# A change to a kernel

A Trainium2 kernel in Tile for eight cores. Each change is traced through the code before it is run; then its result is given, and at the end why.

## The reference

~~~python
import jax, jax.numpy as jnp
from jax import lax
import numpy as np
D_MODEL = 1024
BATCH = 1
SEQ = 2048
DEPTH = 1
HG_HEADS = 8
HG_DK = 128
HG_DV = D_MODEL // HG_HEADS
HG_CHUNK = 64
RET_HEADS = 8
RET_DV = D_MODEL // RET_HEADS
RET_DK = RET_DV // 2
RET_CHUNK = 128
ROPE_BASE = 10000.0
EPS = 1e-6
HG_Q = HG_HEADS * HG_DK
HG_V = HG_HEADS * HG_DV
RET_Q = RET_HEADS * RET_DK
RET_V = RET_HEADS * RET_DV
SPLITS = [HG_Q, HG_Q, HG_V, HG_V, RET_Q, RET_Q, RET_V, RET_V, D_MODEL, D_MODEL]
D_IN = sum(SPLITS)
kernel_name = "hybrid_hgrn2_retention_gated_block"
def rms_norm(x, g):
    xf = x.astype(jnp.float32)
    y = xf * lax.rsqrt(jnp.mean(xf * xf, axis=-1, keepdims=True) + EPS)
    return (y * g.astype(jnp.float32)).astype(x.dtype)
def head_rms_norm(o, g):
    H, d = o.shape[-2], o.shape[-1]
    y = o * lax.rsqrt(jnp.mean(o * o, axis=-1, keepdims=True) + EPS)
    y = y * g.astype(jnp.float32).reshape(H, d)
    return y.reshape(o.shape[0], o.shape[1], H * d)
def rotary(t, pos):
    dk = t.shape[-1]
    inv_freq = 1.0 / (ROPE_BASE ** jnp.linspace(0.0, 1.0, dk // 2, dtype=jnp.float32))
    ang = pos.astype(jnp.float32)[:, None] * inv_freq[None, :]
    cos = jnp.cos(ang)[None, :, None, :]
    sin = jnp.sin(ang)[None, :, None, :]
    t1, t2 = t[..., : dk // 2], t[..., dk // 2:]
    return jnp.concatenate([t1 * cos - t2 * sin, t1 * sin + t2 * cos], axis=-1)
def hgrn2_chunkwise(q, fpre, v, lb):
    B, L, H, dk = q.shape
    dv = v.shape[-1]
    C = HG_CHUNK
    N = L // C
    q = jax.nn.silu(q)
    lbh = lb.astype(jnp.float32).reshape(H, dk)
    f = lbh + (1.0 - lbh) * jax.nn.sigmoid(fpre)
    k = 1.0 - f
    logf = jnp.log(f)
    def to_chunks(t):
        return t.reshape(B, N, C, H, t.shape[-1]).transpose(1, 0, 3, 2, 4)
    mask = jnp.tril(jnp.ones((C, C), dtype=bool))[:, :, None]
    def step(S, inp):
        qc, kc, lfc, vc = inp
        b = jnp.cumsum(lfc, axis=2)
        inter = jnp.einsum('bhtd,bhde->bhte', qc * jnp.exp(b), S)
        diff = b[:, :, :, None, :] - b[:, :, None, :, :]
        decay = jnp.exp(jnp.where(mask, diff, -jnp.inf))
        A = jnp.einsum('bhtsd,bhsd->bhts', qc[:, :, :, None, :] * decay, kc)
        intra = jnp.einsum('bhts,bhse->bhte', A, vc)
        b_last = b[:, :, -1:, :]
        S_new = jnp.exp(b_last[:, :, 0, :])[..., None] * S + jnp.einsum(
            'bhsd,bhse->bhde', kc * jnp.exp(b_last - b), vc)
        return S_new, inter + intra
    S0 = jnp.zeros((B, H, dk, dv), jnp.float32)
    _, o = lax.scan(step, S0, (to_chunks(q), to_chunks(k), to_chunks(logf), to_chunks(v)))
    return o.transpose(1, 0, 3, 2, 4).reshape(B, L, H, dv)
def retention_chunkwise(q, k, v):
    B, L, H, dk = q.shape
    dv = v.shape[-1]
    C = RET_CHUNK
    N = L // C
    log_gamma = jnp.log(1.0 - jnp.exp2(-5.0 - jnp.arange(H, dtype=jnp.float32)))
    k = k * (dk ** -0.5)
    qc = q.reshape(B, N, C, H, dk).transpose(0, 3, 1, 2, 4)
    kc = k.reshape(B, N, C, H, dk).transpose(0, 3, 1, 2, 4)
    vc = v.reshape(B, N, C, H, dv).transpose(0, 3, 1, 2, 4)
    idx = jnp.arange(C, dtype=jnp.float32)
    rel = idx[:, None] - idx[None, :]
    Dm = jnp.where(rel >= 0, jnp.exp(log_gamma[:, None, None] * jnp.maximum(rel, 0.0)), 0.0)
    scores = jnp.einsum('bhnid,bhnjd->bhnij', qc, kc) * Dm[:, None]
    intra = jnp.einsum('bhnij,bhnje->bhnie', scores, vc)
    zeta = jnp.exp(log_gamma[:, None] * (C - 1.0 - idx))
    chunk_state = jnp.einsum('bhnjd,bhnje->bhnde', kc * zeta[:, None, :, None], vc)
    chunk_decay = jnp.exp(log_gamma * C)[None, :, None, None]
    def step(R, s):
        return chunk_decay * R + s, R
    R0 = jnp.zeros((B, H, dk, dv), jnp.float32)
    _, R_prev = lax.scan(step, R0, chunk_state.transpose(2, 0, 1, 3, 4))
    R_prev = R_prev.transpose(1, 2, 0, 3, 4)
    xi = jnp.exp(log_gamma[:, None] * (idx + 1.0))
    cross = jnp.einsum('bhnid,bhnde->bhnie', qc * xi[:, None, :, None], R_prev)
    return (intra + cross).transpose(0, 2, 3, 1, 4).reshape(B, L, H, dv)
def setup_float32(seed: int = 0) -> dict:
    key = jax.random.key(0)
    ks = jax.random.split(key, 12)
    f32 = jnp.float32
    x = jax.random.normal(ks[0], (BATCH, SEQ, D_MODEL), f32)
    c = jax.random.normal(ks[1], (BATCH, D_MODEL), f32)
    norm_g = 1.0 + 0.05 * jax.random.normal(ks[2], (DEPTH, D_MODEL), f32)
    w_ada = 0.5 * D_MODEL ** -0.5 * jax.random.normal(ks[3], (DEPTH, D_MODEL, 3 * D_MODEL), f32)
    b_ada = 0.02 * jax.random.normal(ks[4], (DEPTH, 3 * D_MODEL), f32)
    w_in = D_MODEL ** -0.5 * jax.random.normal(ks[5], (DEPTH, D_MODEL, D_IN), f32)
    hg_lb_logits = 0.5 * jax.random.normal(ks[6], (DEPTH + 1, HG_Q), f32)
    hg_norm_g = 1.0 + 0.05 * jax.random.normal(ks[7], (DEPTH, HG_V), f32)
    ret_norm_g = 1.0 + 0.05 * jax.random.normal(ks[8], (DEPTH, RET_V), f32)
    w_out = D_MODEL ** -0.5 * jax.random.normal(ks[9], (DEPTH, D_MODEL, D_MODEL), f32)
    final_g = 1.0 + 0.05 * jax.random.normal(ks[10], (D_MODEL,), f32)
    return {"x": x, "c": c, "norm_g": norm_g, "w_ada": w_ada, "b_ada": b_ada,
            "w_in": w_in, "hg_lb_logits": hg_lb_logits, "hg_norm_g": hg_norm_g,
            "ret_norm_g": ret_norm_g, "w_out": w_out, "final_g": final_g}
def reference_float32(x, c, norm_g, w_ada, b_ada, w_in, hg_lb_logits, hg_norm_g, ret_norm_g, w_out, final_g):
    B, L, D = x.shape
    pos = jnp.arange(L, dtype=jnp.int32)
    lower_bounds = jnp.cumsum(jax.nn.softmax(hg_lb_logits.astype(jnp.float32), axis=0), axis=0)
    offsets = np.cumsum([0] + SPLITS)[1:-1].tolist()
    for layer in range(DEPTH):
        mod = jax.nn.silu(c) @ w_ada[layer] + b_ada[layer]
        shift, scale, gate = jnp.split(mod[:, None, :], 3, axis=-1)
        h = rms_norm(x, norm_g[layer]) * (1.0 + scale) + shift
        proj = h @ w_in[layer]
        (hq, hf, hi, hz, rq, rk, rv, rz, ga, gb) = jnp.split(proj, offsets, axis=-1)
        f32 = jnp.float32
        oA = hgrn2_chunkwise(hq.astype(f32).reshape(B, L, HG_HEADS, HG_DK),
                             hf.astype(f32).reshape(B, L, HG_HEADS, HG_DK),
                             hi.astype(f32).reshape(B, L, HG_HEADS, HG_DV),
                             lower_bounds[layer])
        uA = head_rms_norm(oA, hg_norm_g[layer]) * jax.nn.silu(hz.astype(f32))
        qB = rotary(rq.astype(f32).reshape(B, L, RET_HEADS, RET_DK), pos)
        kB = rotary(rk.astype(f32).reshape(B, L, RET_HEADS, RET_DK), pos)
        oB = retention_chunkwise(qB, kB, rv.astype(f32).reshape(B, L, RET_HEADS, RET_DV))
        uB = head_rms_norm(oB, ret_norm_g[layer]) * jax.nn.silu(rz.astype(f32))
        m = (jax.nn.sigmoid(ga.astype(f32)) * uA + jax.nn.sigmoid(gb.astype(f32)) * uB).astype(x.dtype)
        x = x + gate * (m @ w_out[layer])
    return rms_norm(x, final_g)
_drawn_inputs = setup_float32
def setup_float32(seed=0):
    import zlib
    import numpy as np
    out = dict(_drawn_inputs(seed))
    spreads = {}
    factors = {'norm_g': 4.096, 'b_ada': 3.833, 'hg_lb_logits': 8.0, 'hg_norm_g': 8.0, 'ret_norm_g': 8.0}
    for name, (base, spread) in spreads.items():
        noise = np.random.default_rng([zlib.crc32(name.encode()), seed]).standard_normal(out[name].shape)
        drawn = base * np.exp(spread * noise) if base else spread * noise
        out[name] = __import__('jax').numpy.asarray(drawn.astype(out[name].dtype))
    for name, factor in factors.items():
        out[name] = (out[name] * factor).astype(out[name].dtype)
    return out
def setup_inputs():
    return {k: jnp.asarray(v).astype(jnp.bfloat16) for k, v in setup_float32(0).items()}
def reference(**inputs):
    out = reference_float32(**{k: v.astype(jnp.float32) for k, v in inputs.items()})
    return jax.tree.map(lambda v: v.astype(jnp.bfloat16), out)
~~~

## The kernel

This version passes the check below.

~~~python
import numpy as np
import ml_dtypes
import concourse.bass as bass
from concourse import mybir
BF = mybir.dt.bfloat16
F32 = mybir.dt.float32
U16 = mybir.dt.uint16
A = mybir.AluOpType
AF = mybir.ActivationFunctionType
D, L, P = 1024, 2048, 128
NB, CB = 4, 4
EPS = 1e-6
GROUP = [list(range(8))]
LEVELS = (1, 2, 4, 8, 16, 32, 64)
def input_shard_spec():
    return {"c": (None, ("core_a", "core_b", "hbm")), "w_ada": (None, ("core_a", "core_b", "hbm"), None)}
def _tables():
    pos = np.arange(L, dtype=np.float64)
    inv = 1.0 / (10000.0 ** np.linspace(0.0, 1.0, 32))
    ang = pos[:, None] * inv[None, :]
    cs = np.stack([np.cos(ang), np.sin(ang)])
    cs = cs.reshape(2, 16, P, 32).transpose(2, 0, 1, 3)
    rot = np.zeros((8, P, 2, 16, 2, 32))
    gam = np.zeros((8, P, 1), np.float32)
    i = np.arange(P, dtype=np.float64)
    for h in range(8):
        g = 1.0 - 2.0 ** (-5.0 - h)
        rot[h, :, :, :, 0, :] = cs * (g ** (i + 1))[:, None, None, None]
        rot[h, :, :, :, 1, :] = cs * (g ** -(i + 1) * 64.0 ** -0.5)[:, None, None, None]
        gam[h] = g ** 128
    s = np.arange(P)[:, None]
    masks = np.zeros((P, 7 * 64 + P + P), np.uint16)
    for li, c in enumerate(LEVELS):
        t = np.array([u for u in range(P) if (u // c) % 2 == 1])[None, :]
        masks[:, li * 64:(li + 1) * 64] = (s // (2 * c) == t // (2 * c)) & ((s // c) % 2 == 0)
    masks[:, 448:448 + P] = np.eye(P)
    masks[:, 448 + P:] = s <= np.arange(P)[None, :]
    return (rot.reshape(8, P, 2048).astype(ml_dtypes.bfloat16), gam, masks,
            np.eye(P).astype(ml_dtypes.bfloat16))
def kernel(tc, ins, outs):
    nc = tc.nc
    ET = mybir.EngineType
    with tc.manual_schedule(engines={ET.PE, ET.DVE, ET.Activation, ET.Pool, ET.SP}):
        _kernel(tc, nc, ins, outs[0])
def _kernel(tc, nc, ins, out):
    V, S, G, T = nc.vector, nc.scalar, nc.gpsimd, nc.tensor
    rot_np, gam_np, mask_np, eye_np = _tables()
    rot_d = nc.inline_tensor(rot_np, name="rot_tab")
    gam_d = nc.inline_tensor(gam_np, name="gam_tab")
    mask_d = nc.inline_tensor(mask_np, name="mask_tab")
    eye_d = nc.inline_tensor(eye_np, name="eye_tab")
    with tc.sbuf_pool(name="const", bufs=1) as cp, \
            tc.sbuf_pool(name="work", bufs=2) as wp, \
            tc.psum_pool(name="psum", bufs=2) as pp:
        def ptile(tag, shape=(P, 512), dt=F32, bufs=2):
            return pp.tile(list(shape), dt, tag=tag, name=tag, bufs=bufs)
        def const(name, shape, dt=BF):
            return cp.tile(list(shape), dt, name=name)
        eye = const("eye", [P, P])
        rows = const("rows", [34, P])
        xt = [const(f"xt{j}", [P, D]) for j in range(2)]
        wada = const("wada", [P, 3 * D])
        W = const("W", [P, 8, 1152])
        wout = const("wout", [P, 8, D])
        rot = const("rot", [P, 2, 16, 64])
        gam = const("gam", [P, 1], F32)
        masks = const("masks", [P, 704], U16)
        gnrm = const("gnrm", [P, 2, P])
        fing = const("fing", [P, D])
        mhalf = const("mhalf", [P, 16], F32)
        ones = const("ones", [P, P])
        warm = const("warm", [P, 512])
        mall = const("mall", [P, 8, 16], F32)
        gall = const("gall", [P, 8, 8], F32)
        hTp = [const(f"hTp{j}", [P, 2, 8, 8, 64]) for j in range(2)]
        hT = [hTp[b // 2][:, b % 2] for b in range(NB)]
        mrecv = [const(f"mrecv{j}", [P, 8, P]) for j in range(2)]
        orecv = [const(f"orecv{j}", [P, 8, D]) for j in range(2)]
        csl32 = const("csl32", [P, 3], F32)
        csl = const("csl", [P, 1])
        ccol = const("ccol", [P, 1])
        S.dma_start(out=ccol[:], in_=ins["c"].rearrange("o p -> p o"))
        S.dma_start(out=wada[:, 0:2048], in_=ins["w_ada"][0, :, 0:2048])
        pid = nc.sync.partition_id()
        SP = nc.sync
        def load_x(j, h):
            SP.dma_start(out=xt[j][64 * h:64 * h + 64, :],
                         in_=ins["x"][0, bass.ds(pid * 64 + 512 * (2 * j + h), 64), :])
        wi = ins["w_in"][0].rearrange("(k p) n -> p k n", p=P)
        def loadw(dst, src, n):
            SP.dma_start(out=W[:, :, dst:dst + n], in_=wi[:, :, bass.ds(pid * n + src, n)])
        def hold(ap):
            V.memset(ap, 0.0)
        load_x(0, 0)
        load_x(0, 1)
        SP.dma_start(out=eye[:], in_=eye_d[:, :])
        loadw(128, 1024, 128)
        SP.dma_start(out=rows[0:24, :], in_=ins["b_ada"].rearrange("o (k p) -> (o k) p", p=P))
        SP.dma_start(out=rows[24:32, :], in_=ins["norm_g"].rearrange("o (k p) -> (o k) p", p=P))
        SP.dma_start(out=rows[32:34, :], in_=ins["hg_lb_logits"][:, bass.ds(pid * 128, 128)])
        loadw(0, 0, 128)
        loadw(256, 2048, 128)
        V.memset(warm[:], 0.0)
        V.memset(mhalf[:], -0.5)
        V.memset(ones[:], 1.0)
        S.activation(csl32[:, 2:3], mhalf[:, 0:1], AF.Sigmoid)
        def dummy(n):
            pw = ptile("st", bufs=1)
            for _ in range(n):
                T.matmul(pw[:], ones[:], warm[:], start=True, stop=True)
        dummy(6)
        S.activation(csl32[:, 0:1], ccol[:], AF.Sigmoid)
        V.tensor_tensor(csl[:], ccol[:], csl32[:, 0:1], A.mult)
        mpart = const("mpart", [P, 24], F32)
        amod = const("amod", [P, 24], F32)
        gate = const("gate", [P, D])
        snd = [const(f"snd{b}", [P, 8, 64]) for b in range(NB)]
        xsq = const("xsq", [P, D])
        xn = [const(f"xn{j}", [P, D]) for j in range(2)]
        xr = const("xr", [P, 4], F32)
        pt = ptile("tr", (P, 1024), BF, 1)
        cc_box = tc.collective(replica_groups=GROUP, sems=14, stream="all",
                               shared_outs=[mall[:], gall[:]] + hT + [t[:] for t in mrecv] + [t[:] for t in orecv])
        cc = cc_box.__enter__()
        def bcast(i, dst, src, pat, kw="repeat"):
            inc = cc.remote_dma_broadcast_einops(dst, src, remote_sem=cc.sems[i], **{kw: pat})
            cc.wait_inc(cc.sems[i], inc, acquire=[dst])
        RP, HP, AP_ = "R p f -> S p R f", "R p k f -> S p k R f", "R p S f -> S p R f"
        pm = ptile("proj")
        for n in range(16):
            T.matmul(pm[:, n:n + 1], wada[:, 128 * n:128 * n + 128], csl[:], start=True, stop=True)
        V.tensor_copy(mpart[:, 0:16], pm[:, 0:16])
        dummy(5)
        bcast(0, mall[:], mpart[:, 0:16], RP)
        Asb = [const(f"Asb{i}", [P, CB, P]) for i in range(2)]
        qkr = [const(f"qkr{i}", [P, CB, 192]) for i in range(2)]
        for i in range(2):
            G.memset(Asb[i][:], 0.0)
            G.memset(qkr[i][:], 0.0)
        def xnorm(j):
            S.activation(xsq[:], xt[j][:], AF.Square, accum_out=xr[:, j:j + 1])
            V.tensor_scalar(xr[:, j:j + 1], xr[:, j:j + 1], 1.0 / D, EPS, A.mult, A.add)
            G.tensor_tensor(xr[:, 2 + j:3 + j], xr[:, j:j + 1], mhalf[:, 0:1], A.pow)
            V.tensor_scalar(xn[j][:], xt[j][:], xr[:, 2 + j:3 + j], None, A.mult)
        def xtrans(j):
            px = ptile("lev", (P, 1024), BF)
            for k in range(8):
                T.transpose(px[:, 128 * k:128 * k + 128], xn[j][:, 128 * k:128 * k + 128], eye[:])
            return px[:].rearrange("p (k h i) -> p k h i", k=8, h=2)
        xnorm(0)
        px0 = xtrans(0)
        V.tensor_copy(snd[0][:, 0:4], px0[:, 0:4, 0, :])
        bcast(1, hT[0][:, 0:4], snd[0][:, 0:4], HP)
        S.copy(snd[0][:, 4:8], px0[:, 4:8, 0, :])
        bcast(2, hT[0][:, 4:8], snd[0][:, 4:8], HP)
        S.copy(snd[1][:], px0[:, :, 1, :])
        hold(W[0:1, 0, 384:385])
        loadw(384, 4096, 64)
        loadw(448, 4608, 64)
        loadw(512, 5120, 128)
        SP.dma_start(out=masks[:], in_=mask_d[:, :])
        load_x(1, 0)
        load_x(1, 1)
        T.transpose(pt[:, 0:34], rows[:], eye[0:34, 0:34])
        cols = const("cols", [P, 34], F32)
        V.tensor_copy(cols[:], pt[:, 0:34])
        lb = const("lb", [P, 4], F32)
        V.tensor_tensor(lb[:, 0:1], cols[:, 32:33], cols[:, 33:34], A.subtract)
        S.activation(lb[:, 1:2], lb[:, 0:1], AF.Sigmoid)
        S.activation(lb[:, 2:3], lb[:, 0:1], AF.Sigmoid, scale=-1.0)
        V.tensor_scalar(lb[:, 3:4], lb[:, 2:3], -1.0, None, A.mult)
        V.tensor_reduce(amod[:, 0:16], mall[:].rearrange("p r f -> p f r"), mybir.AxisListType.X, A.add)
        V.tensor_tensor(amod[:, 0:16], amod[:, 0:16], cols[:, 0:16], A.add)
        V.scalar_tensor_tensor(amod[:, 8:16], amod[:, 8:16], 1.0, cols[:, 24:32], A.add, A.mult)
        dummy(8)
        ofin = [const(f"ofin{j}", [P, D]) for j in range(2)]
        pending = []
        def defer(n, fn):
            pending.append([n, fn])
        def tick():
            for it in pending:
                it[0] -= 1
            ready = [it for it in pending if it[0] <= 0]
            pending[:] = [it for it in pending if it[0] > 0]
            for _, fn in ready:
                fn()
        def flush():
            while pending:
                tick()
        st = [dict() for _ in range(NB)]
        def projT(b, col):
            ps = ptile("proj")
            o4 = ps[:].rearrange("p (r i c) -> p c r i", r=2, c=CB)
            for k in range(8):
                T.matmul(o4, W[:, k, col:col + 128],
                         hT[b][:, k].rearrange("p (c r) i -> p c r i", r=2), start=(k == 0), stop=(k == 7))
                if k == 3:
                    tick()
                    yield None
            tick()
            yield ps
        def projN(b, c, lo, hi):
            ps = ptile("proj")
            for k in range(8):
                T.matmul(ps[:, 0:hi - lo], hT[b][:, k].rearrange("p r i -> p (r i)")[:, 128 * c:128 * c + 128],
                         W[:, k, lo:hi], start=(k == 0), stop=(k == 7))
                if k == 3:
                    tick()
                    yield None
            tick()
            yield ps
        def gen_qf(b):
            d = st[b]
            for ps in projT(b, 128):
                if ps is None:
                    yield
            sg = wp.tile([P, 512], F32, name="sg", bufs=1)
            S.activation(sg[:], ps[:], AF.Sigmoid)
            d["f"] = f = wp.tile([P, P, CB], F32, name="f")
            d["kk"] = kk = wp.tile([P, P, CB], BF, name="kk")
            d["Tf"] = Tf = [f[:]]
            d["Tb"] = Tb = []
            G.tensor_scalar(f[:].rearrange("p t c -> p (t c)"), sg[:], lb[:, 2:3], lb[:, 1:2], A.mult, A.add)
            n = P
            for _ in range(7):
                n //= 2
                tf = wp.tile([P, n, CB], F32, name=f"tf{n}", bufs=(2 if n == 1 else 1))
                pr = Tf[-1].rearrange("p (n two) c -> p n two c", two=2)
                G.tensor_tensor(tf[:], pr[:, :, 0, :], pr[:, :, 1, :], A.mult)
                Tf.append(tf[:])
            defer(1, lambda: V.tensor_scalar(kk[:].rearrange("p t c -> p (t c)"), sg[:], lb[:, 3:4], lb[:, 2:3], A.mult, A.add))
            def tbcopy(i):
                def go():
                    tb = wp.tile([P, P >> i, CB], BF, name=f"tb{P >> i}")
                    S.copy(tb[:], Tf[i])
                    Tb.append(tb[:])
                return go
            for i in range(7):
                defer(2 + i, tbcopy(i))
            yield
            for ps in projT(b, 0):
                if ps is None:
                    yield
            sq = wp.tile([P, 512], BF, name="sq", bufs=1)
            S.activation(sq[:], ps[:], AF.Sigmoid)
            d["q"] = q = wp.tile([P, P, CB], BF, name="q")
            defer(1, lambda: V.tensor_tensor(q[:].rearrange("p t c -> p (t c)"), ps[:], sq[:], A.mult))
            yield
        def gen_v(b):
            d = st[b]
            d["vv"] = vv = wp.tile([P, CB, 384], BF, name="vv")
            m1 = wp.tile([P, CB, 2, 2, 32], BF, name="m1", bufs=1)
            m2 = wp.tile([P, CB, 2, 2, 32], BF, name="m2", bufs=1)
            qkr_ = qkr[b % 2]
            qk = vv[:, :, 128:256].rearrange("p c (a h d) -> p c a h d", a=2, h=2)
            rv_ = qkr_[:, :, 0:128].rearrange("p c (a h d) -> p c a h d", a=2, h=2)
            def rotary(c0):
                cc = slice(c0, c0 + 2)
                for hh in range(2):
                    cs = [rot[:, w, CB * b + c0:CB * b + c0 + 2, :].rearrange("p c (a d) -> p c a d", a=2) for w in range(2)]
                    G.tensor_tensor(m1[:, cc, :, hh, :], qk[:, cc, :, hh, :], cs[0], A.mult)
                    G.tensor_tensor(m2[:, cc, :, hh, :], qk[:, cc, :, hh, :], cs[1], A.mult)
                G.tensor_tensor(rv_[:, cc, :, 0, :], m1[:, cc, :, 0, :], m2[:, cc, :, 1, :], A.subtract)
                G.tensor_tensor(rv_[:, cc, :, 1, :], m1[:, cc, :, 1, :], m2[:, cc, :, 0, :], A.add)
            for c in range(CB):
                for ps in projN(b, c, 256, 640):
                    if ps is None:
                        yield
                S.copy(vv[:, c, :], ps[:, 0:384])
                if c % 2:
                    rotary(c - 1)
                yield
        def gen_g(b):
            d = st[b]
            sz = wp.tile([P, CB, 512], BF, name="sz", bufs=1)
            zz = wp.tile([P, CB, 256], BF, name="zz", bufs=1)
            d["gg"] = gg = wp.tile([P, CB, 256], BF, name="gg")
            def mult_z(c, ps):
                return lambda: V.tensor_tensor(zz[:, c, :], ps[:, 0:256], sz[:, c, 0:256], A.mult)
            def mult_g(c):
                cc = slice(c - 1, c + 1)
                return lambda: V.tensor_tensor(gg[:, cc], zz[:, cc], sz[:, cc, 256:512], A.mult)
            for c in range(CB):
                for ps in projN(b, c, 640, 1152):
                    if ps is None:
                        yield
                S.activation(sz[:, c, :], ps[:], AF.Sigmoid)
                defer(1, mult_z(c, ps))
                if c % 2:
                    cc = slice(c - 1, c + 1)
                    G.tensor_tensor(sz[:, cc, 256:512], sz[:, cc, 256:512],
                                    gnrm[:].rearrange("p a e -> p (a e)").unsqueeze(1).to_broadcast([P, 2, 256]), A.mult)
                    defer(3, mult_g(c))
                yield
        def gen_att(b):
            d = st[b]
            q, kk, Tf, Tb, vv = d["q"], d["kk"], d["Tf"], d["Tb"], d["vv"]
            qf = q[:].rearrange("p t c -> p (t c)")
            Ab = Asb[b % 2]
            qkr_ = qkr[b % 2]
            qkT = wp.tile([P, CB, 2, P], BF, name="qkT", bufs=1)
            sc = wp.tile([P, CB, P], BF, name="sc", bufs=1)
            kt = wp.tile([P, CB, P], BF, name="kt", bufs=1)
            def ret_t():
                pq = ptile("tr", (P, 1024), BF, 1)
                for c in range(CB):
                    T.transpose(pq[:, 256 * c:256 * c + 128], qkr_[:, c, 0:128], eye[:])
                    T.transpose(pq[:, 256 * c + 128:256 * c + 256], qkr_[:, c, 64:192], eye[:])
                S.copy(qkT[:].rearrange("p c a t -> p (c a t)"), pq[:])
            def ret_s():
                pscr = ptile("lev")
                for c in range(CB):
                    T.matmul(pscr[:, 128 * c:128 * c + 128], qkT[:, c, 1, :], qkT[:, c, 0, :], start=True, stop=True)
                V.tensor_tensor(sc[:], pscr[:].rearrange("p (c t) -> p c t", c=CB),
                                masks[:, 576:704].unsqueeze(1).to_broadcast([P, CB, P]), A.mult)
            def ret_u():
                pst = ptile("st", bufs=1)
                for c in range(CB):
                    T.matmul(pst[:, 128 * c:128 * c + 128], qkr_[:, c, 64:192], vv[:, c, 256:384], start=True, stop=True)
                d["R"] = Rn = wp.tile([P, CB, P], F32, name="Rn")
                d["Rb"] = Rb = wp.tile([P, CB, P], BF, name="Rb")
                for c in range(CB):
                    prev = Rn[:, c - 1] if c else (st[b - 1]["R"][:, CB - 1] if b else None)
                    if prev is None:
                        V.tensor_copy(Rn[:, 0], pst[:, 0:128])
                    else:
                        V.scalar_tensor_tensor(Rn[:, c], prev, gam[:, 0:1], pst[:, 128 * c:128 * c + 128], A.mult, A.add)
                S.activation(Rb[:], Rn[:], AF.Copy, scale=gam[:, 0:1])
            def outs(a, lhs, vo, lhs2, key):
                po = ptile("o")
                for c in range(CB):
                    first = b == 0 and c == 0
                    T.matmul(po[:, 128 * c:128 * c + 128], lhs(c), vv[:, c, vo:vo + 128], start=True, stop=first)
                    if not first:
                        T.matmul(po[:, 128 * c:128 * c + 128], lhs2(c), d[key][:, c - 1] if c else st[b - 1][key][:, CB - 1],
                                 start=False, stop=True)
                for c in range(CB):
                    S.activation(junk[:], po[:, 128 * c:128 * c + 128], AF.Square, accum_out=ss[:, a, c:c + 1])
                G.tensor_scalar(ss[:, a], ss[:, a], 1.0 / P, EPS, A.mult, A.add)
                G.tensor_tensor(rs[:, a], ss[:, a], mhalf[:, 0:CB], A.pow)
                return po
            def gated(a, po):
                for c in range(CB):
                    V.scalar_tensor_tensor(m_[:, a, c, :], po[:, 128 * c:128 * c + 128], rs[:, a, c:c + 1],
                                           d["gg"][:, c, 128 * a:128 * a + 128], A.mult, A.mult)
            ss = wp.tile([P, 2, CB], F32, name="ss")
            rs = wp.tile([P, 2, CB], F32, name="rs")
            junk = wp.tile([P, P], BF, name="junk")
            m_ = wp.tile([P, 2, CB, P], BF, name="m_", bufs=1)
            pd = ptile("lev")
            for c in range(CB):
                T.matmul(pd[:, 128 * c:128 * c + 128], kk[:, :, c], q[:, :, c], start=True, stop=True)
            V.tensor_tensor(qf, qf, Tb[0].rearrange("p t c -> p (t c)"), A.mult)
            V.copy_predicated(Ab[:], masks[:, 448:576].unsqueeze(1).to_broadcast([P, CB, P]),
                              pd[:].rearrange("p (c t) -> p c t", c=CB))
            yield 1
            for li, c2 in enumerate(LEVELS):
                qv = q[:].rearrange("p (n two w) c -> p n two w c", two=2, w=c2)
                kv = kk[:].rearrange("p (n two w) c -> p n two w c", two=2, w=c2)
                nb = 64 // c2
                pl_ = ptile("lev")
                for c in range(CB):
                    T.matmul(pl_[:, 64 * c:64 * c + 64].rearrange("p (n w) -> p n w", w=c2),
                             kk[:, :, c], qv[:, :, 1, :, c], start=True, stop=True)
                tbv = Tb[li].rearrange("p (n two) c -> p n two c", two=2)
                for dst, src in ((qv[:, :, 1], tbv[:, :, 0, :]), (kv[:, :, 0], tbv[:, :, 1, :])):
                    V.tensor_tensor(dst, dst, src.unsqueeze(2).to_broadcast([P, nb, c2, CB]), A.mult)
                Av = Ab[:].rearrange("p c (n two w) -> p c n two w", two=2, w=c2)
                if c2 == 64 or c2 == 1:
                    ov = Av[:, :, 0, 1, :] if c2 == 64 else Av[:, :, :, 1, 0]
                    V.copy_predicated(ov, masks[:, 64 * li:64 * li + 64].unsqueeze(1).to_broadcast([P, CB, 64]),
                                      pl_[:, 0:256].rearrange("p (c t) -> p c t", c=CB))
                else:
                    V.copy_predicated(
                        Av[:, :, :, 1, :],
                        masks[:, 64 * li:64 * li + 64].rearrange("p (n w) -> p n w", w=c2).unsqueeze(1).to_broadcast([P, CB, nb, c2]),
                        pl_[:, 0:256].rearrange("p (c n w) -> p c n w", c=CB, w=c2))
                yield 1
                if li == 2:
                    ret_t()
                    yield 1
                if li == 3:
                    ret_s()
                    ret_u()
                    yield 1
                if li == 6:
                    poB = outs(1, lambda c: sc[:, c, :], 256, lambda c: qkT[:, c, 0, :], "Rb")
                    yield 1
            pk = ptile("tr", (P, 1024), BF, 1)
            for c in range(CB):
                T.transpose(pk[:, 128 * c:128 * c + 128], kk[:, :, c], eye[:])
            S.copy(kt[:].rearrange("p c d -> p (c d)"), pk[:, 0:512])
            yield 2
            pst = ptile("st", bufs=1)
            for c in range(CB):
                T.matmul(pst[:, 128 * c:128 * c + 128], kt[:, c, :], vv[:, c, 0:128], start=True, stop=True)
            d["S"] = Sn = wp.tile([P, CB, P], F32, name="Sn")
            d["Sb"] = Sb = wp.tile([P, CB, P], BF, name="Sb")
            for c in range(CB):
                prev = Sn[:, c - 1] if c else (st[b - 1]["S"][:, CB - 1] if b else None)
                if prev is None:
                    V.tensor_copy(Sn[:, 0], pst[:, 0:128])
                else:
                    V.scalar_tensor_tensor(Sn[:, c], prev, Tf[7][:, 0, c:c + 1], pst[:, 128 * c:128 * c + 128], A.mult, A.add)
            S.copy(Sb[:], Sn[:])
            yield 2
            poA = outs(0, lambda c: Ab[:, c, :], 0, lambda c: q[:, :, c], "Sb")
            yield 1
            gated(1, poB)
            yield 1
            gated(0, poA)
            V.tensor_tensor(m_[:, 0], m_[:, 0], m_[:, 1], A.add)
            yield 1.5
            pmt = ptile("tr", (P, 1024), BF, 1)
            mT = wp.tile([P, 512], BF, name="mT")
            for c in range(CB):
                T.transpose(pmt[:, 128 * c:128 * c + 128], m_[:, 0, c, :], eye[:])
            S.copy(mT[:], pmt[:, 0:512])
            mdst = mrecv[b // 2][:, :, 64 * (b % 2):64 * (b % 2) + 64]
            bcast(7 + b, mdst, mT[:].rearrange("p (s f) -> p s f", s=8), AP_, "rearrange")
            yield 0.5
        def gen_fin(blocks, sem, early=True):
            j = blocks[0] // 2
            lo, hi = 64 * (blocks[0] % 2), 64 * (blocks[-1] % 2) + 64
            of = ofin[j]
            orv = orecv[j][lo:hi]
            py = [None, None]
            yb = wp.tile([P, D], F32, name="yb", bufs=1)
            fs = wp.tile([P, 4], F32, name="fs")
            junk = wp.tile([P, 512], BF, name="fj", bufs=1)
            for hh in range(2):
                py[hh] = ptile("proj")
                T.matmul(py[hh][0:hi], eye[:, 0:hi], xt[j][:, 512 * hh:512 * hh + 512], start=True, stop=False)
                for k in range(8):
                    T.matmul(py[hh][0:hi], mrecv[j][:, k, 0:hi], wout[:, k, 512 * hh:512 * hh + 512], start=False, stop=(k == 7))
                    if k == 3:
                        tick()
                        yield
                tick()
                S.activation(junk[lo:hi], py[hh][lo:hi], AF.Square, accum_out=fs[lo:hi, hh:hh + 1])
                if early:
                    S.copy(yb[lo:hi, 512 * hh:512 * hh + 512], py[hh][lo:hi])
                yield
            V.tensor_tensor(fs[lo:hi, 2:3], fs[lo:hi, 0:1], fs[lo:hi, 1:2], A.add)
            V.tensor_scalar(fs[lo:hi, 2:3], fs[lo:hi, 2:3], 1.0 / D, EPS, A.mult, A.add)
            G.tensor_tensor(fs[lo:hi, 3:4], fs[lo:hi, 2:3], mhalf[lo:hi, 0:1], A.pow)
            for hh in range(2):
                V.scalar_tensor_tensor(of[lo:hi, 512 * hh:512 * hh + 512], yb[lo:hi, 512 * hh:512 * hh + 512] if early else py[hh][lo:hi], fs[lo:hi, 3:4],
                                       fing[lo:hi, 512 * hh:512 * hh + 512], A.mult, A.mult)
            bcast(sem, orv, of[lo:hi], RP)
            for b in blocks:
                SP.dma_start(out=out[0, 512 * b:512 * b + 512, :].rearrange("(r i) d -> i r d", i=64),
                             in_=orecv[j][64 * (b % 2):64 * (b % 2) + 64, :, :])
        def run(*gens):
            for g in gens:
                for _ in g:
                    pass
            flush()
        def chain(*gens):
            for g in gens:
                yield from g
        def merge(a, b, scale=1.0):
            acc = 0.0
            for w in a:
                acc += w * scale
                if acc < 1.0:
                    tick()
                while acc >= 1.0:
                    if next(b, tick) is tick:
                        tick()
                    acc -= 1.0
            for _ in b:
                pass
            flush()
        for k in range(8):
            if k % 3 == 2:
                S.activation(hT[0][:, k], hT[0][:, k], AF.Identity, bias=amod[:, k:k + 1], scale=amod[:, 8 + k:9 + k])
            else:
                V.tensor_scalar(hT[0][:, k], hT[0][:, k], amod[:, 8 + k:9 + k], amod[:, k:k + 1], A.mult, A.add)
        def affine(b):
            for k in range(8):
                V.tensor_scalar(snd[b][:, k, :], snd[b][:, k, :], amod[:, 8 + k:9 + k], amod[:, k:k + 1], A.mult, A.add)
            bcast(b + 2, hT[b], snd[b][:], HP)
        affine(1)
        hold(W[0:1, 0, 640:641])
        SP.dma_start(out=rot[:].rearrange("p a b c -> p (a b c)"), in_=rot_d[bass.ds(pid, 1), :, :].rearrange("o p f -> (o p) f"))
        SP.dma_start(out=gam[:], in_=gam_d[bass.ds(pid, 1), :, :].rearrange("o p f -> (o p) f"))
        loadw(640, 3072, 128)
        loadw(768, 6144, 128)
        loadw(896, 7168, 128)
        loadw(1024, 8192, 128)
        SP.dma_start(out=gnrm[:, 0, :], in_=ins["hg_norm_g"][:, bass.ds(pid * 128, 128)].to_broadcast([P, P]))
        SP.dma_start(out=gnrm[:, 1, :], in_=ins["ret_norm_g"][:, bass.ds(pid * 128, 128)].to_broadcast([P, P]))
        SP.dma_start(out=wada[:, 2048:3072], in_=ins["w_ada"][0, :, 2048:3072])
        run(chain(gen_qf(0), gen_v(0)))
        def gen_x1():
            xnorm(1)
            for _ in range(4):
                yield
            px1 = xtrans(1)
            S.copy(snd[2][:], px1[:, :, 0, :])
            S.copy(snd[3][:], px1[:, :, 1, :])
            yield
            affine(2)
            yield
            affine(3)
        def gen_gate():
            pmg = ptile("proj")
            for n in range(8):
                T.matmul(pmg[:, n:n + 1], wada[:, 2048 + 128 * n:2176 + 128 * n], csl[:], start=True, stop=True)
            V.tensor_copy(mpart[:, 16:24], pmg[:, 0:8])
            bcast(6, gall[:], mpart[:, 16:24], RP)
            SP.dma_start(out=wout[:], in_=ins["w_out"][0].rearrange("(k p) n -> p k n", p=P))
            SP.dma_start(out=fing[:], in_=ins["final_g"].rearrange("(o n) -> o n", o=1).to_broadcast([P, D]))
            for _ in range(6):
                yield
            V.tensor_reduce(amod[:, 16:24], gall[:].rearrange("p r f -> p f r"), mybir.AxisListType.X, A.add)
            V.tensor_tensor(amod[:, 16:24], amod[:, 16:24], cols[:, 16:24], A.add)
            dg = xsq[:].rearrange("p (k e) -> p k e", k=8)
            for k in range(8):
                V.tensor_scalar(dg[:, k], eye[:], amod[:, 16 + k:17 + k], None, A.mult)
            yield
            yield
            for h in range(2):
                pg = ptile("proj")
                for k in range(4):
                    T.matmul(pg[:, 128 * k:128 * k + 128], ones[:], dg[:, 4 * h + k], start=True, stop=True)
                S.copy(gate[:, 512 * h:512 * h + 512], pg[:])
                yield
        def gen_wout():
            for k in range(8):
                V.tensor_tensor(wout[:, k, :], wout[:, k, :], gate[:], A.mult)
                yield
                yield
        def both(a, b):
            for _ in a:
                next(b, None)
                yield
            for _ in b:
                yield
        merge(gen_att(0), both(chain(gen_qf(1), gen_g(0), gen_v(1)), chain(gen_x1(), gen_gate())))
        merge(gen_att(1), both(chain(gen_qf(2), gen_g(1), gen_v(2)), gen_wout()))
        merge(gen_att(2), chain(gen_qf(3), gen_g(2), gen_fin([0, 1], 11), gen_v(3)), 1.25)
        merge(gen_att(3), chain(gen_g(3), gen_fin([2], 12)), 0.8)
        run(gen_fin([3], 13, False))
        cc_box.__exit__(None, None, None)
~~~

## The check

Each version is built for the chip and then run in the instruction-level simulator with its race detector on. The run must end, and the outputs must be finite and agree with the reference within bounds. A version can fail by a data race, a semaphore race, a deadlock, NaN or inf, wrong values, a read of memory that it has not written, or a refusal by the build. The simulator fills memory that was never written with NaN and refuses most reads of bytes that still belong to an earlier tile. Tile gives a tile its slot at its first write; tiles of one tag take their slots in the order in which the code first writes them, while other ready work may be reordered; a deadlock over slots is found when the kernel is built.

## Change 1, to the kernel above

~~~diff
--- before.py
+++ after.py
@@ -100,6 +100,7 @@
         SP.dma_start(out=rows[32:34, :], in_=ins["hg_lb_logits"][:, bass.ds(pid * 128, 128)])
         loadw(0, 0, 128)
         loadw(256, 2048, 128)
+        SP.dma_start(out=wada[:, 2048:3072], in_=ins["w_ada"][0, :, 2048:3072])
         V.memset(warm[:], 0.0)
         V.memset(mhalf[:], -0.5)
         V.memset(ones[:], 1.0)
@@ -108,7 +109,7 @@
             pw = ptile("st", bufs=1)
             for _ in range(n):
                 T.matmul(pw[:], ones[:], warm[:], start=True, stop=True)
-        dummy(6)
+        dummy(8)
         S.activation(csl32[:, 0:1], ccol[:], AF.Sigmoid)
         V.tensor_tensor(csl[:], ccol[:], csl32[:, 0:1], A.mult)
         mpart = const("mpart", [P, 24], F32)
@@ -117,7 +118,7 @@
         snd = [const(f"snd{b}", [P, 8, 64]) for b in range(NB)]
         xsq = const("xsq", [P, D])
         xn = [const(f"xn{j}", [P, D]) for j in range(2)]
-        xr = const("xr", [P, 4], F32)
+        xr = const("xr", [P, 8], F32)
         pt = ptile("tr", (P, 1024), BF, 1)
         cc_box = tc.collective(replica_groups=GROUP, sems=14, stream="all",
                                shared_outs=[mall[:], gall[:]] + hT + [t[:] for t in mrecv] + [t[:] for t in orecv])
@@ -130,49 +131,63 @@
         for n in range(16):
             T.matmul(pm[:, n:n + 1], wada[:, 128 * n:128 * n + 128], csl[:], start=True, stop=True)
         V.tensor_copy(mpart[:, 0:16], pm[:, 0:16])
-        dummy(5)
+        dummy(9)
         bcast(0, mall[:], mpart[:, 0:16], RP)
+        def xnorm(j):
+            S.activation(xsq[:, 0:512], xt[j][:, 0:512], AF.Square, accum_out=xr[:, 4 * j:4 * j + 1])
+            if j == 0:
+                V.tensor_tensor(xsq[:, 512:1024], xt[j][:, 512:1024], xt[j][:, 512:1024], A.mult)
+                V.tensor_reduce(xr[:, 1:2], xsq[:, 512:1024], mybir.AxisListType.X, A.add)
+            else:
+                S.activation(xsq[:, 512:1024], xt[j][:, 512:1024], AF.Square, accum_out=xr[:, 4 * j + 1:4 * j + 2])
+        def xscale(j):
+            G.tensor_tensor(xr[:, 4 * j + 2:4 * j + 3], xr[:, 4 * j:4 * j + 1], xr[:, 4 * j + 1:4 * j + 2], A.add)
+            G.tensor_scalar(xr[:, 4 * j + 2:4 * j + 3], xr[:, 4 * j + 2:4 * j + 3], 1.0 / D, EPS, A.mult, A.add)
+            G.tensor_tensor(xr[:, 4 * j + 3:4 * j + 4], xr[:, 4 * j + 2:4 * j + 3], mhalf[:, 0:1], A.pow)
+        def xmul(j):
+            for h in range(2):
+                V.tensor_scalar(xn[j][:, 512 * h:512 * h + 512], xt[j][:, 512 * h:512 * h + 512], xr[:, 4 * j + 3:4 * j + 4], None, A.mult)
+        def xtrans(j):
+            px = ptile("lev", (P, 1024), BF)
+            for k in range(8):
+                T.transpose(px[:, 128 * k:128 * k + 128], xn[j][:, 128 * k:128 * k + 128], eye[:])
+            return px[:].rearrange("p (k h i) -> p k h i", k=8, h=2)
+        cols = const("cols", [P, 34], F32)
+        lb = const("lb", [P, 4], F32)
+        xnorm(0)
+        xscale(0)
+        T.transpose(pt[:, 0:34], rows[:], eye[0:34, 0:34])
+        V.tensor_copy(cols[:], pt[:, 0:34])
+        xmul(0)
+        px0 = xtrans(0)
+        V.tensor_copy(snd[0][:, 0:4], px0[:, 0:4, 0, :])
+        bcast(1, hT[0][:, 0:4], snd[0][:, 0:4], HP)
+        S.copy(snd[0][:, 4:8], px0[:, 4:8, 0, :])
+        bcast(2, hT[0][:, 4:8], snd[0][:, 4:8], HP)
+        V.tensor_reduce(amod[:, 0:16], mall[:].rearrange("p r f -> p f r"), mybir.AxisListType.X, A.add)
+        V.tensor_tensor(amod[:, 0:16], amod[:, 0:16], cols[:, 0:16], A.add)
+        V.scalar_tensor_tensor(amod[:, 8:16], amod[:, 8:16], 1.0, cols[:, 24:32], A.add, A.mult)
+        S.copy(snd[1][:], px0[:, :, 1, :])
+        hold(W[0:1, 0, 384:385])
+        loadw(384, 4096, 64)
+        loadw(448, 4608, 64)
+        loadw(512, 5120, 128)
+        load_x(1, 0)
+        load_x(1, 1)
+        SP.dma_start(out=masks[:], in_=mask_d[:, :])
+        V.tensor_tensor(lb[:, 0:1], cols[:, 32:33], cols[:, 33:34], A.subtract)
+        S.activation(lb[:, 1:2], lb[:, 0:1], AF.Sigmoid)
+        S.activation(lb[:, 2:3], lb[:, 0:1], AF.Sigmoid, scale=-1.0)
+        G.tensor_scalar(lb[:, 3:4], lb[:, 2:3], -1.0, None, A.mult)
+        pmg = ptile("o")
+        for n in range(8):
+            T.matmul(pmg[:, n:n + 1], wada[:, 2048 + 128 * n:2176 + 128 * n], csl[:], start=True, stop=True)
+        dummy(8)
         Asb = [const(f"Asb{i}", [P, CB, P]) for i in range(2)]
         qkr = [const(f"qkr{i}", [P, CB, 192]) for i in range(2)]
         for i in range(2):
             G.memset(Asb[i][:], 0.0)
             G.memset(qkr[i][:], 0.0)
-        def xnorm(j):
-            S.activation(xsq[:], xt[j][:], AF.Square, accum_out=xr[:, j:j + 1])
-            V.tensor_scalar(xr[:, j:j + 1], xr[:, j:j + 1], 1.0 / D, EPS, A.mult, A.add)
-            G.tensor_tensor(xr[:, 2 + j:3 + j], xr[:, j:j + 1], mhalf[:, 0:1], A.pow)
-            V.tensor_scalar(xn[j][:], xt[j][:], xr[:, 2 + j:3 + j], None, A.mult)
-        def xtrans(j):
-            px = ptile("lev", (P, 1024), BF)
-            for k in range(8):
-                T.transpose(px[:, 128 * k:128 * k + 128], xn[j][:, 128 * k:128 * k + 128], eye[:])
-            return px[:].rearrange("p (k h i) -> p k h i", k=8, h=2)
-        xnorm(0)
-        px0 = xtrans(0)
-        V.tensor_copy(snd[0][:, 0:4], px0[:, 0:4, 0, :])
-        bcast(1, hT[0][:, 0:4], snd[0][:, 0:4], HP)
-        S.copy(snd[0][:, 4:8], px0[:, 4:8, 0, :])
-        bcast(2, hT[0][:, 4:8], snd[0][:, 4:8], HP)
-        S.copy(snd[1][:], px0[:, :, 1, :])
-        hold(W[0:1, 0, 384:385])
-        loadw(384, 4096, 64)
-        loadw(448, 4608, 64)
-        loadw(512, 5120, 128)
-        SP.dma_start(out=masks[:], in_=mask_d[:, :])
-        load_x(1, 0)
-        load_x(1, 1)
-        T.transpose(pt[:, 0:34], rows[:], eye[0:34, 0:34])
-        cols = const("cols", [P, 34], F32)
-        V.tensor_copy(cols[:], pt[:, 0:34])
-        lb = const("lb", [P, 4], F32)
-        V.tensor_tensor(lb[:, 0:1], cols[:, 32:33], cols[:, 33:34], A.subtract)
-        S.activation(lb[:, 1:2], lb[:, 0:1], AF.Sigmoid)
-        S.activation(lb[:, 2:3], lb[:, 0:1], AF.Sigmoid, scale=-1.0)
-        V.tensor_scalar(lb[:, 3:4], lb[:, 2:3], -1.0, None, A.mult)
-        V.tensor_reduce(amod[:, 0:16], mall[:].rearrange("p r f -> p f r"), mybir.AxisListType.X, A.add)
-        V.tensor_tensor(amod[:, 0:16], amod[:, 0:16], cols[:, 0:16], A.add)
-        V.scalar_tensor_tensor(amod[:, 8:16], amod[:, 8:16], 1.0, cols[:, 24:32], A.add, A.mult)
-        dummy(8)
         ofin = [const(f"ofin{j}", [P, D]) for j in range(2)]
         pending = []
         def defer(n, fn):
@@ -326,19 +341,22 @@
                     else:
                         V.scalar_tensor_tensor(Rn[:, c], prev, gam[:, 0:1], pst[:, 128 * c:128 * c + 128], A.mult, A.add)
                 S.activation(Rb[:], Rn[:], AF.Copy, scale=gam[:, 0:1])
-            def outs(a, lhs, vo, lhs2, key):
+            def intra(lhs, vo):
                 po = ptile("o")
                 for c in range(CB):
-                    first = b == 0 and c == 0
-                    T.matmul(po[:, 128 * c:128 * c + 128], lhs(c), vv[:, c, vo:vo + 128], start=True, stop=first)
-                    if not first:
-                        T.matmul(po[:, 128 * c:128 * c + 128], lhs2(c), d[key][:, c - 1] if c else st[b - 1][key][:, CB - 1],
-                                 start=False, stop=True)
+                    T.matmul(po[:, 128 * c:128 * c + 128], lhs(c), vv[:, c, vo:vo + 128], start=True, stop=(b == 0 and c == 0),
+                             skip_group_check=True)
+                return po
+            def inter(po, lhs, key):
+                for c in range(CB):
+                    if b or c:
+                        T.matmul(po[:, 128 * c:128 * c + 128], lhs(c), d[key][:, c - 1] if c else st[b - 1][key][:, CB - 1],
+                                 start=False, stop=True, skip_group_check=True)
+            def norms(a, po):
                 for c in range(CB):
                     S.activation(junk[:], po[:, 128 * c:128 * c + 128], AF.Square, accum_out=ss[:, a, c:c + 1])
                 G.tensor_scalar(ss[:, a], ss[:, a], 1.0 / P, EPS, A.mult, A.add)
                 G.tensor_tensor(rs[:, a], ss[:, a], mhalf[:, 0:CB], A.pow)
-                return po
             def gated(a, po):
                 for c in range(CB):
                     V.scalar_tensor_tensor(m_[:, a, c, :], po[:, 128 * c:128 * c + 128], rs[:, a, c:c + 1],
@@ -378,19 +396,23 @@
                 yield 1
                 if li == 2:
                     ret_t()
-                    yield 1
+                    yield 0.5
                 if li == 3:
                     ret_s()
+                    yield 0.5
+                if li == 4:
                     ret_u()
-                    yield 1
+                    yield 1.5
                 if li == 6:
-                    poB = outs(1, lambda c: sc[:, c, :], 256, lambda c: qkT[:, c, 0, :], "Rb")
-                    yield 1
+                    poB = intra(lambda c: sc[:, c, :], 256)
+                    inter(poB, lambda c: qkT[:, c, 0, :], "Rb")
+                    norms(1, poB)
+                    yield 0.5
             pk = ptile("tr", (P, 1024), BF, 1)
             for c in range(CB):
                 T.transpose(pk[:, 128 * c:128 * c + 128], kk[:, :, c], eye[:])
             S.copy(kt[:].rearrange("p c d -> p (c d)"), pk[:, 0:512])
-            yield 2
+            yield 1.5
             pst = ptile("st", bufs=1)
             for c in range(CB):
                 T.matmul(pst[:, 128 * c:128 * c + 128], kt[:, c, :], vv[:, c, 0:128], start=True, stop=True)
@@ -403,13 +425,24 @@
                 else:
                     V.scalar_tensor_tensor(Sn[:, c], prev, Tf[7][:, 0, c:c + 1], pst[:, 128 * c:128 * c + 128], A.mult, A.add)
             S.copy(Sb[:], Sn[:])
-            yield 2
-            poA = outs(0, lambda c: Ab[:, c, :], 0, lambda c: q[:, :, c], "Sb")
             yield 1
+            poA = intra(lambda c: Ab[:, c, :], 0)
+            yield 1.5
+            inter(poA, lambda c: q[:, :, c], "Sb")
+            norms(0, poA)
+            yield 1
+            if b == NB - 1:
+                flush()
             gated(1, poB)
-            yield 1
-            gated(0, poA)
-            V.tensor_tensor(m_[:, 0], m_[:, 0], m_[:, 1], A.add)
+            if b == NB - 1:
+                next(tail_fin)
+                next(tail_fin)
+            yield 1.5
+            for h in range(2):
+                for c in (2 * h, 2 * h + 1):
+                    V.scalar_tensor_tensor(m_[:, 0, c, :], poA[:, 128 * c:128 * c + 128], rs[:, 0, c:c + 1],
+                                           d["gg"][:, c, 0:128], A.mult, A.mult)
+                V.tensor_tensor(m_[:, 0, 2 * h:2 * h + 2], m_[:, 0, 2 * h:2 * h + 2], m_[:, 1, 2 * h:2 * h + 2], A.add)
             yield 1.5
             pmt = ptile("tr", (P, 1024), BF, 1)
             mT = wp.tile([P, 512], BF, name="mT")
@@ -491,56 +524,55 @@
         loadw(1024, 8192, 128)
         SP.dma_start(out=gnrm[:, 0, :], in_=ins["hg_norm_g"][:, bass.ds(pid * 128, 128)].to_broadcast([P, P]))
         SP.dma_start(out=gnrm[:, 1, :], in_=ins["ret_norm_g"][:, bass.ds(pid * 128, 128)].to_broadcast([P, P]))
-        SP.dma_start(out=wada[:, 2048:3072], in_=ins["w_ada"][0, :, 2048:3072])
-        run(chain(gen_qf(0), gen_v(0)))
+        SP.dma_start(out=wout[:], in_=ins["w_out"][0].rearrange("(k p) n -> p k n", p=P))
+        SP.dma_start(out=fing[:], in_=ins["final_g"].rearrange("(o n) -> o n", o=1).to_broadcast([P, D]))
+        V.tensor_copy(mpart[:, 16:24], pmg[:, 0:8])
+        bcast(6, gall[:], mpart[:, 16:24], RP)
         def gen_x1():
+            yield
+            yield
             xnorm(1)
-            for _ in range(4):
-                yield
+            xscale(1)
+            yield
+            yield
+            V.tensor_reduce(amod[:, 16:24], gall[:].rearrange("p r f -> p f r"), mybir.AxisListType.X, A.add)
+            V.tensor_tensor(amod[:, 16:24], amod[:, 16:24], cols[:, 16:24], A.add)
+            xmul(1)
+            yield
+            yield
             px1 = xtrans(1)
             S.copy(snd[2][:], px1[:, :, 0, :])
             S.copy(snd[3][:], px1[:, :, 1, :])
             yield
+            yield
             affine(2)
-            yield
             affine(3)
-        def gen_gate():
-            pmg = ptile("proj")
-            for n in range(8):
-                T.matmul(pmg[:, n:n + 1], wada[:, 2048 + 128 * n:2176 + 128 * n], csl[:], start=True, stop=True)
-            V.tensor_copy(mpart[:, 16:24], pmg[:, 0:8])
-            bcast(6, gall[:], mpart[:, 16:24], RP)
-            SP.dma_start(out=wout[:], in_=ins["w_out"][0].rearrange("(k p) n -> p k n", p=P))
-            SP.dma_start(out=fing[:], in_=ins["final_g"].rearrange("(o n) -> o n", o=1).to_broadcast([P, D]))
-            for _ in range(6):
-                yield
-            V.tensor_reduce(amod[:, 16:24], gall[:].rearrange("p r f -> p f r"), mybir.AxisListType.X, A.add)
-            V.tensor_tensor(amod[:, 16:24], amod[:, 16:24], cols[:, 16:24], A.add)
             dg = xsq[:].rearrange("p (k e) -> p k e", k=8)
             for k in range(8):
                 V.tensor_scalar(dg[:, k], eye[:], amod[:, 16 + k:17 + k], None, A.mult)
             yield
-            yield
             for h in range(2):
-                pg = ptile("proj")
+                pg = ptile("o")
                 for k in range(4):
                     T.matmul(pg[:, 128 * k:128 * k + 128], ones[:], dg[:, 4 * h + k], start=True, stop=True)
                 S.copy(gate[:, 512 * h:512 * h + 512], pg[:])
-                yield
+        def both(a, b):
+            for _ in a:
+                next(b, None)
+                yield
+            for _ in b:
+                yield
+        run(both(chain(gen_qf(0), gen_v(0)), gen_x1()))
         def gen_wout():
             for k in range(8):
                 V.tensor_tensor(wout[:, k, :], wout[:, k, :], gate[:], A.mult)
                 yield
                 yield
-        def both(a, b):
-            for _ in a:
-                next(b, None)
-                yield
-            for _ in b:
-                yield
-        merge(gen_att(0), both(chain(gen_qf(1), gen_g(0), gen_v(1)), chain(gen_x1(), gen_gate())))
-        merge(gen_att(1), both(chain(gen_qf(2), gen_g(1), gen_v(2)), gen_wout()))
+        merge(gen_att(0), chain(gen_qf(1), gen_g(0), gen_v(1)), 1.03)
+        merge(gen_att(1), both(chain(gen_qf(2), gen_g(1), gen_v(2)), gen_wout()), 1.03)
         merge(gen_att(2), chain(gen_qf(3), gen_g(2), gen_fin([0, 1], 11), gen_v(3)), 1.25)
-        merge(gen_att(3), chain(gen_g(3), gen_fin([2], 12)), 0.8)
+        tail_fin = gen_fin([2], 12)
+        merge(gen_att(3), gen_g(3), 0.55)
+        run(tail_fin)
         run(gen_fin([3], 13, False))
         cc_box.__exit__(None, None, None)
~~~

### Trace

1. The diff, in order.
 - The `wada[:, 2048:3072]` load moves early on SP, and `dummy(6)` becomes `dummy(8)` (tag `st`).
 - `xr` grows from 4 to 8 fp32 columns. `dummy(5)` becomes `dummy(9)`.
 - `xnorm` splits into `xnorm`/`xscale`/`xmul`, indexing `xr[:, 4j..4j+3]` and the halves of `xsq`. The `cols`, `lb` and `amod[:, 0:16]` work moves.
 - `pmg` moves from tag `proj` to tag `o`, and its matmuls run before the collective of semaphore 6.
 - The `Asb`/`qkr` memsets on G move later.
 - `outs` splits into `intra`, `inter` and `norms`, with `skip_group_check=True`, on tag `o`.
 - The yields in `gen_att` change, `ret_u` moves to `li == 4`, and `gated(0)` is unrolled in halves.
 - For b = 3 there are `flush()` and two `next(tail_fin)`.
 - `wout`, `fing`, the `mpart[:, 16:24]` copy and `bcast(6, ...)` move before `gen_qf(0)`. `gen_x1` absorbs the gate work, with `pg` on tag `o`. Three of the four merges change scale.

2. `xr` indices. For j=0, `xnorm` writes columns 0 (ScalarE) and 1 (`tensor_reduce`). `xscale` writes column 2 from 0+1, then scales it, then writes column 3 by pow. `xmul` reads column 3. For j=1 the columns are 4, 5, 6, 7. The largest slice is `xr[:, 7:8]` of 8. The G operands are all SBUF, so PSUM is not touched by GpSimd. `mhalf` is memset earlier. Every read column has a writer.

3. `cols` and `amod`. `rows[0:34]` is filled by three loads, then `T.transpose(pt[:, 0:34], ...)`, then `V.tensor_copy(cols[:], pt[:, 0:34])`, which precedes the uses `cols[:, 0:16]`, `cols[:, 24:32]` and `cols[:, 32:34]`. VectorE now blocks on `mall` before it does the `lb` subtract. Could that block forever? `mall` needs each core's `bcast(0, ...)`, whose input `mpart[:, 0:16]` is copied on V before. No core's send of semaphore 0 stands behind the reduction. `px0` copies for `snd[0][:, 0:4]` also stand before it, so it cannot hang.

4. `pmg` on tag `o`, two slots. The first writes on this tag run `pmg`, `pg`, `pg`, then `poB`, `poA` of block 0. `pmg` is read by `V.tensor_copy(mpart[:, 16:24], pmg[:, 0:8])` before `gen_x1` runs, so the second `pg` gets a freed slot. The `pg` tiles are released by `S.copy(gate...)`. Bank total by tag: `st` 1, `tr` 1, `proj` 2, `lev` 2, `o` 2, that is 8, unchanged.

5. `gen_x1` now runs inside `run(both(chain(gen_qf(0), gen_v(0)), gen_x1()))`. The first chain yields 4 + 8 = 12 times, and the rest of `gen_x1` is drained afterwards. `xnorm(1)` writes `xsq`, and later `dg` writes all 1024 columns of `xsq` for the gate; those are ordinary tracked accesses. `gall` is acquired by the wait on semaphore 6 before the reduction. `gate` is written there and first read by `gen_wout` in the second merge. `wout` is loaded before. This holds.

6. `tail_fin`. It is bound before `merge(gen_att(3), gen_g(3), 0.55)` and is read only when b = 3. The yield weights before `gated(1, poB)` total 1 + 7 + 0.5 + 0.5 + 1.5 + 0.5 + 1.5 + 1 + 1.5 + 1 = 16, times 0.55 = 8.8, and `gen_g(3)` has 8 yields, so its last step is issued; `flush()` then runs the deferred multiplies that write `gg`. Two nexts of `gen_fin([2], 12)` reach the end of `hh = 0`. Its inputs are `mrecv[1][:, :, 0:64]`, received under semaphore 9 from block 2; block 3 lands in columns 64:128. Disjoint, and `run(tail_fin)` finishes it. No cycle appears.
 For other blocks `gg` comes at most 12 steps into the second generator, which 16 weights at 1.03 or 1.25 reach; the deferred products have several ticks left.

7. `ret_u` at `li == 4`: `Rb` is made before `inter(poB, ..., "Rb")` at `li == 6`. `sc` and `qkT` come from `li == 3` and `li == 2`. `Sb` is written before `inter(poA, ..., "Sb")`. Writers precede readers.

8. The split of `outs`. `po = ptile("o")` is `(P, 512)` fp32, 2048 bytes, exactly one bank. Before, the order was c=0 start, c=0 accumulate, c=1 start, c=1 accumulate, and so on: each group closed before the next opened. Now `intra` issues, for c = 0, 1, 2, 3, a matmul into columns 128c..128c+127 with `start=True`, all four first; `inter` then issues `start=False` matmuls into the same columns. Does the first pass's state survive until the second?

9. The Trainium skill's page on PSUM says that a `first_mm` matmul clears the written bits over the whole 2 KiB bank, across the quadrants it writes, whichever bytes it writes, and leaves the data. All 128 output partitions are written, so all four quadrants are cleared. Block b = 1, by hand:
 - `intra` c=0: bits cleared, columns 0..127 set.
 - c=1: the whole bank cleared, only 128..255 set.
 - c=2: only 256..383 set.
 - c=3: only 384..511 set.
 - `inter` c=0, `start=False`, columns 0..127: bits clear, so it overwrites the intra-chunk part.
 - c=1 and c=2: also overwrite. c=3: bits set, so it adds correctly.
 For b = 0, chunk 0 has no `inter` and keeps its data; chunks 1 and 2 lose theirs. TensorE matmuls complete in program order, so this happens on every schedule.

10. Does anything restore the bits? Nothing lies between the passes but `yield 1.5` for `poA`, and nothing at all for `poB`; VectorE and ScalarE accesses would not set them in any case. The written bits are followed by the simulator, and `skip_group_check=True` asks that this grouping not be checked. The same page states that this mistake gives wrong numbers and no error. `norms` then squares the reduced `po`, and `gated` multiplies it: the results stay finite (EPS keeps the power bounded), but both the HGRN2 and the retention outputs lack the intra-chunk term in chunks 0, 1, 2 of blocks 1 to 3, and in 1 and 2 of block 0. That is most of the tokens, and head normalization does not undo it. The gains of about 8 on `hg_norm_g` and `ret_norm_g` carry it into the output.

11. Weighing. The spaces, operands, waits and first writes examined close. The certain fault is the four `start=True` matmuls in one bank ahead of their `start=False` partners, on every schedule and every core. It raises nothing on the way: no race, since PE order holds, and no unwritten read, since all columns are written. The forecast is finite output that misses the bounds.

Verdict before the run: it gives wrong values (chance of passing: 6 in 100).

### Result

The version gave wrong values.

~~~text
AssertionError: relative error 8.515330e-01 > 2e-2
assert 0.8515329548017544 < 0.02
~~~

## Trying a fix

Steps 8 to 10 found the fault: the four `start=True` matmuls of `intra` lose intra-chunk terms before `inter` runs, hence a relative error of 8.515330e-01 against 2e-2. Only chunk 0's matmul may clear the bank; the split stays.

~~~diff
--- before.py
+++ after.py
@@ -345,5 +345,5 @@
                 po = ptile("o")
                 for c in range(CB):
-                    T.matmul(po[:, 128 * c:128 * c + 128], lhs(c), vv[:, c, vo:vo + 128], start=True, stop=(b == 0 and c == 0),
+                    T.matmul(po[:, 128 * c:128 * c + 128], lhs(c), vv[:, c, vo:vo + 128], start=(c == 0), stop=(b == 0 and c == 0),
                              skip_group_check=True)
                 return po
~~~

Chunk 0 clears the bank's bits; chunks 1 to 3 find theirs clear, overwrite their own columns and set them. `inter` then adds everywhere, and PE order keeps the sequence. No bank or wait is added. The risks are a refusal of `start=False` on columns a former `o` tile used, and a second value fault hidden by the first, perhaps in the reordered gate or `tail_fin`. Both look small. Chance of passing: 88 in 100.

The patched version passed the check.

The run confirms that one clear per bank gives right values with `intra` and `inter` still split; it does not show either pass alone, and the patched version was not run on a chip. The patch cures the fault and gives up nothing. "lose intra-chunk terms before `inter` runs" is false: only the written bits go then, and the sums stay until `inter` overwrites them. No other place needs mending.

## Why change 1 failed

The deciding rule is from the Trainium skill's PSUM page: a starting matmul clears the written bits of the whole 2 KiB bank in the quadrants it writes, and keeps the data. Before the change each group closed before the next opened, which protected these lines. A chip would be harmed too: the same page gives wrong numbers and no error, measured on trn2 (this kernel not run there).

The trace in hindsight. Steps 8 to 10 decided it, and their chunk count is right. Step 5's count of 12 also holds: `gen_qf` yields twice per projection, 4 in all, and `gen_v` twice for each of four chunks, 8. Step 6's 8.8 against 8 yields recounts too. Step 5 is false in "the rest of `gen_x1` is drained afterwards": `gen_x1` has 9 yields, so the tenth of the 12 paired steps ends it and nothing is left to drain; the verdict does not turn on it. The failing run settles that the build went through with `skip_group_check=True`, and the pass of the patched version that steps 2 to 7 hid no second failure.

To carry over. When several accumulation groups that share a PSUM bank and a quadrant of 32 partitions are split into a first pass and a later accumulating pass, check how often the written bits there are cleared before the second pass: of these groups' matmuls only the first one issued may start, and the groups must use disjoint columns. Groups in different quadrants of the bank are independent.
